# A change to a kernel

A Trainium2 kernel in Tile. Each change is traced through the code before it is run; then its result is given, and at the end why.

## The inputs

From the reference program:

~~~python
D_MODEL = 1024
BATCH = 1
SEQ = 256
DEPTH = 1
D_MIX = D_MODEL
C_CONV = D_MIX // 4
C_POOL = D_MIX // 4
C_ATTN = D_MIX - C_CONV - C_POOL
DIFF_HEADS = 4
DIFF_HEAD_DIM = C_ATTN // (2 * DIFF_HEADS)
CONV_WIDTH = 31
POOL_WINDOWS = (2, 4, 8, 16)
POOL_GROUP = C_POOL // len(POOL_WINDOWS)
N_IN = 2 * C_CONV + C_POOL + 3 * C_ATTN
N_EXPERT_GROUPS = 4
EXPERTS_PER_GROUP = 4
N_EXPERTS = N_EXPERT_GROUPS * EXPERTS_PER_GROUP
D_EXPERT = D_MODEL // 4
MOE_TOP_K = 2
ATTN_BLOCK = 128
NORM_EPS = 1e-6
DEPTH_2 = 2
HEAD_DIM = 64
A_Q_HEADS = 8
A_KV_HEADS = 2
WINDOW = 128
B_HEADS = 8
WIN_ROWS = 8
WIN_COLS = 16
QCOLS = 16
KCOLS = QCOLS + WIN_COLS
C_Q_HEADS = 8
C_KV_HEADS = 2
A_Q = A_Q_HEADS * HEAD_DIM
A_KV = A_KV_HEADS * HEAD_DIM
B_W = B_HEADS * HEAD_DIM
C_Q = C_Q_HEADS * HEAD_DIM
C_KV = C_KV_HEADS * HEAD_DIM
BRANCH_WIDTH = A_Q
N_BRANCH = 3
IN_SIZES = (A_Q, A_KV, A_KV, B_W, B_W, B_W, C_Q, C_KV, C_KV, N_BRANCH * D_MODEL)
D_FF = 2816
META = 16
BLOCK = 128
def setup_inputs(seed=0):
    out = dict(first_inputs(seed))
    for name, value in second_inputs(seed + 1).items():
        if name != "x":
            out[name + "_2"] = value
    return out
def setup_inputs(seed=0):
    import zlib
    import numpy as np
    out = dict(_drawn_inputs(seed))
    spreads = {}
    factors = {'conv_b': 3.695,
     'conv_ln_g': 4.726,
     'conv_ln_b': 7.047,
     'conv_pw_b': 3.74,
     'pool_scale': 3.844,
     'q_norm_g': 4.844,
     'k_norm_g': 4.341,
     'router_g_b': 8.0,
     'router_e_b': 8.0,
     'ffn1_norm_2': 6.122,
     'mix_norm_2': 8.0,
     'sink_a_2': 8.0,
     'rpb_b_2': 6.469,
     'qnorm_c_2': 8.0,
     'knorm_c_2': 8.0,
     'ffn2_norm_2': 6.295,
     'final_norm_2': 2.726}
    for name, (base, spread) in spreads.items():
        noise = np.random.default_rng([zlib.crc32(name.encode()), seed]).standard_normal(out[name].shape)
        drawn = base * np.exp(spread * noise) if base else spread * noise
        out[name] = __import__('jax').numpy.asarray(drawn.astype(out[name].dtype))
    for name, factor in factors.items():
        out[name] = (out[name] * factor).astype(out[name].dtype)
    return out
~~~

## The kernel

This version passes the check below. Parts that the changes do not touch are left out, as marked.

~~~python
from contextlib import ExitStack
import numpy as np
import concourse.bass as bass
from concourse import mybir
F32 = mybir.dt.float32
F32R = mybir.dt.float32r
I32 = mybir.dt.int32
AF = mybir.ActivationFunctionType
ALU = mybir.AluOpType
AX = mybir.AxisListType
PSUM = bass.MemoryType.PSUM
D = 1024
KC = 8
S = 256
META = 16
T = S + META
# ... lines 17 to 22 left out
HD = 64
RSQRT_MAGIC = float(0x5F3759DF)
LAM_INIT = 0.8 - 0.6 * float(np.exp(0.0))
# ... lines 26 to 28 left out
def order(ms, kc, first):
    out = [(k, m) for k in range(kc) for m in ms[:first]]
    for m in ms[first:]:
        out += [(k, m) for k in range(kc)]
    return out
FFN_IN_MS = [m for c in range(FC) for m in (c, FC + c)]
Z_MS = (
    [("ka", 0), ("qa", 0), ("va", 0), ("qa", 1), ("qa", 2), ("qa", 3)]
    + [(n, i) for i in range(4) for n in ("kb", "qb", "vb")]
    + [("g", m) for m in range(4)]
    + [("kc", 0), ("qc", 0), ("qc", 1), ("qc", 2), ("qc", 3), ("vc", 0)]
    + [("g", m) for m in range(4, 24)]
# ... lines 41 to 46 stand in the diff
        out += [("in", e)] if e < 16 else []
        out += [("down", e - 1)] if e else []
    return out
def z_columns():
    pair = lambda o, i: np.concatenate([np.arange(o + 64 * h, o + 64 * h + 64) for h in (i, i + 4)])
    run = lambda o, i: np.arange(o + 128 * i, o + 128 * i + 128)
    qa, ka, va, qb, kb, vb, qc, kc, vc, g = np.cumsum([0, 512, 128, 128, 512, 512, 512, 512, 128, 128])
    out = []
    for n, i in Z_MS:
        if n in ("qa", "qc"):
            out.append(pair(qa if n == "qa" else qc, i))
        else:
# ... lines 59 to 65 stand in the diff
    return out
def section_starts():
    out, t = {}, 0
    for n, c in sections():
# ... lines 70 to 73 left out
def cut(w, plan, rows=None, cols=None):
    kc, nm = w.shape[0] // 128, w.shape[1] // 128
    t = w.reshape(kc, 128, nm, 128).transpose(0, 2, 1, 3)
    return t[[k for k, m in plan], [m for k, m in plan]]
def lay_stream(i):
    st = section_starts()
    n_units = -(-st["end"] // UNIT)
    out = np.zeros((n_units, 128, UNIT, 128), np.float32)
    def put(name, tiles):
        t0, o = st[name], 0
        while o < len(tiles):
            u, s = divmod(t0 + o, UNIT)
            n = min(UNIT - s, len(tiles) - o)
            out[u, :, s:s + n] = tiles[o:o + n].transpose(1, 0, 2)
            o += n
    w1 = i["w_in"][0]
    plan = order(range(14), KC, 4)
    put("w1a", cut(w1, [(k, W1_COL[m]) for k, m in plan]))
    put("w1v", cut(w1, [(k, m) for k in range(KC) for m in range(14, 18)]))
    put("pw", cut(i["conv_pw_w"][0], order(range(2), 2, 0)))
    pool = np.zeros((2, 128, 128), np.float32)
    for g in range(4):
# ... lines 96 to 102 stand in the diff
            w = np.concatenate([i["w_gate"][0, e], i["w_up"][0, e]], 1)
            parts.append(cut(w, [(k, m) for k in range(KC) for m in range(4)]))
        else:
            parts.append(cut(i["w_down"][0, e], [(f, m) for f in range(2) for m in range(8)]))
    put("moe", np.concatenate(parts))
    cols = np.concatenate(z_columns())
    hp = np.concatenate([np.arange(64 * h, 64 * h + 64) for c in range(4) for h in (c, c + 4)])
    for l in range(2):
        for f in (1, 2):
            put(f"f{f}i{l}", cut(i[f"ffn{f}_w_in_2"][l], order(FFN_IN_MS, KC, 4)))
            put(f"f{f}o{l}", cut(i[f"ffn{f}_w_out_2"][l], order(range(8), FC, 0)))
        put(f"z{l}", cut(i["w_in_2"][l][:, cols], order(range(len(Z_MS)), KC, 4)))
# ... lines 115 to 125 left out
def lay_params(i):
    parts, at = [], 0
    def add(name, a):
        nonlocal at
        PARAMS[name] = (at, a.shape[1])
        parts.append(a)
        at += a.shape[1]
# ... lines 133 to 149 left out
    lam = np.zeros((128, 4), np.float32)
# ... lines 151 to 166 left out
def shared_tables():
    out = {}
    def add(name, a):
        out[name] = np.asarray(a)
# ... lines 171 to 204 left out
    half = np.zeros((128, 2))
# ... lines 206 to 212 left out
    sel = np.zeros((10, 5, 128))
# ... lines 214 to 218 left out
def block1_tables():
# ... lines 220 to 222 left out
        for qc in range(2):
# ... lines 224 to 229 left out
    sel = np.zeros((16, 8, 128))
    for c in range(8):
        for r in range(2):
            sel[2 * c + r, c, 64 * r:64 * r + 64] = 1
    out["sel"] = sel.reshape(16, 1024)
    return out
def moe_tables():
    return {
        "down": np.broadcast_to(np.arange(N_GROUPS, 0, -1)[None], (128, N_GROUPS)),
# ... lines 239 to 245 stand in the diff
    for _name, _a in _set.items():
        TABLES[_name] = (_at, _a.shape[1])
        _at += _a.shape[1]
def lay_tables(which):
    out = np.zeros((128, sum(a.shape[1] for a in TABLE_SETS[which].values())), np.float32)
    for name, a in TABLE_SETS[which].items():
        o, n = TABLES[name]
        out[:a.shape[0], o:o + n] = a
    return out
class Stream:
    def __init__(self, nc, src, first, last, wraw, wh, wl, depth, ahead):
        self.nc, self.src, self.depth, self.ahead = nc, src, depth, ahead
        self.wraw, self.wh, self.wl = wraw, wh, wl
# ... lines 259 to 261 left out
        self.raw, self.parts = {}, {}
    def load_to(self, n):
        while self.loaded < n and self.loaded * UNIT < self.last:
            t = self.wraw.tile([128, UNIT * 128], F32, name="raw")
            self.nc.sync.dma_start(t, self.src[self.loaded])
            self.raw[self.loaded] = t
            self.loaded += 1
# ... lines 269 to 296 left out
class Weave:
    def __init__(self):
        self.now, self.due = 0, []
    def after(self, ticks, fn):
        self.due.append((self.now + ticks, fn))
# ... lines 302 to 309 left out
    def run(self, fill, events, first, last):
        done = 0
        for _ in fill:
            self.tick()
            if self.now >= first:
                want = len(events) * (self.now + 1 - first) / (last - first)
                while done < min(len(events), int(want)) and events[done]():
                    done += 1
        while done < len(events) or self.due:
            if done < len(events) and events[done]():
                done += 1
            self.tick()
class Kernel:
    def __init__(self, ctx, tc, a):
# ... lines 324 to 326 left out
        self.const = pool("const", 1)
        self.act = pool("act", 1)
        self.tmp = pool("tmp", 2)
        self.tiny = pool("tiny", 4)
        self.mm = pool("mm", 4, space=PSUM)
        self.ps = pool("ps", 1, space=PSUM)
        self.starts = section_starts()
        self.stream = Stream(self.nc, a["stream"], 0, self.starts["end"], pool("wraw", 4), pool("wh", 9), pool("wl", 8), 4, 6)
# ... lines 335 to 347 stand in the diff
            nc.vector.tensor_scalar(self.nsink[:, 9 * l + 8:9 * l + 9], self.param(f"sinkm{l}"), -1.0, None, op0=ALU.mult)
    def weight(self, t):
        h, l = self.stream.chunk(t // CHUNK)
        s = slice(t % CHUNK * 128, t % CHUNK * 128 + 128)
        return h[:, s], l[:, s]
    def weight4(self, t):
        return self.stream.chunk(t // CHUNK)
    def mm_w(self, out, xh, xl, wh, wl, start, stop):
        mm = self.nc.tensor.matmul
        mm(out, xl, wh, start=start, stop=False)
        mm(out, xh, wh, start=False, stop=False)
        mm(out, xh, wl, start=False, stop=stop)
    def mm3(self, out, t, xh, xl, start, stop):
        h, l = self.weight(t)
        mm = self.nc.tensor.matmul
# ... lines 363 to 375 stand in the diff
            seen[m] += 1
            if seen[m] == kc:
                evac(m, acc.pop(m))
                if not every:
                    yield m
            if every and (i + 1) % every == 0:
# ... lines 382 to 388 stand in the diff
    def rsqrt(self, src, shape, mul, name):
        v = self.nc.vector
        a = self.tiny.tile(shape, F32, name=name + "a", tag="rs_a")
        y = self.tiny.tile(shape, F32, name=name + "y", tag="rs_y")
        h = self.tiny.tile(shape, F32, name=name + "h", tag="rs_h")
        t = self.tiny.tile(shape, F32, name=name + "t", tag="rs_t")
        v.tensor_scalar(a, src, mul, EPS, op0=ALU.mult, op1=ALU.add)
        v.tensor_scalar(y.bitcast(I32), a.bitcast(I32), -0.5, RSQRT_MAGIC, op0=ALU.mult, op1=ALU.add)
        v.tensor_scalar(h, a, -0.5, None, op0=ALU.mult)
        for _ in range(3):
            v.tensor_mul(t, y, y)
            v.tensor_mul(t, t, h)
            v.scalar_tensor_tensor(y, t, 1.5, y, op0=ALU.add, op1=ALU.mult)
        return y
    def norm_chunk(self, k, n, gain):
# ... lines 404 to 406 left out
        xh, xl = self.cur
# ... lines 408 to 412 left out
    def square_chunk(self, k, n):
        nc = self.nc
        x = self.X[:, k, :n]
        if k == 0:
            self.sq = self.tmp.tile([128, T], F32, name="sqacc", bufs=1)[:, :n]
# ... lines 418 to 427 left out
            nc.tensor.matmul(p[:, j:j + 1], self.sq[:, c:c + 128], self.table("ones")[:, :1], start=True, stop=True)
        w = len(cuts)
        return self.rsqrt(p[:, :w], [128, w], 1.0 / D, "nr")
    def spread(self, y, n):
        nc = self.nc
        dg = self.tmp.tile([128, T], F32, name="dg", tag="sq1")
        ident = self.table("ident")
        for j in range(2):
            nc.vector.tensor_scalar(dg[:, 128 * j:128 * j + 128], ident, y[:, j:j + 1], None, op0=ALU.mult)
        if n > S:
            nc.vector.tensor_scalar(dg[:, S:T], ident[:, 112:128], y[:, 2:3], None, op0=ALU.mult)
        b = self.ps.tile([128, 512], F32, name="pb", tag="t", bufs=2)[:, :n]
        nc.tensor.matmul(b, self.table("ones"), dg[:, :n], start=True, stop=True)
        return b
    def norm_rows(self, n):
        self.rtok = self.norm_tok(n)
# ... lines 444 to 446 left out
    def new_parts(self):
        self.cur = tuple(self.act.tile([128, KC, T], F32R, name=n) for n in ("xh", "xl"))
    def ffn(self, f, l, n, gain, n_next):
        nc = self.nc
        xh, xl = self.cur
# ... lines 452 to 455 left out
        def evac(m, p):
# ... lines 457 to 459 left out
                g = self.tmp.tile([128, T], F32, name="t2")[:, :n]
# ... lines 461 to 470 left out
        for _ in self.linear(f"f{f}i{l}", order(FFN_IN_MS, KC, 4), KC, lambda k: xh[:, k, :n], lambda k: xl[:, k, :n], n, evac):
# ... lines 472 to 479 left out
        for _ in self.linear(f"f{f}o{l}", order(range(8), FC, 0), FC, lambda k: ah[:, k, :n], lambda k: al[:, k, :n], n, evac2):
            pass
    def block2(self, first=False):
        nc = self.nc
        with ExitStack() as ctx:
# ... lines 485 to 492 left out
            for l in range(2):
                n = T if l == 0 else S
                self.ffn(1, l, T, f"mix_norm{l}", T)
                Mixer(self, l, n, *self.cur).run(lambda k: self.norm_chunk(k, n, f"ffn2_norm{l}"))
                self.ffn(2, l, n, "ffn1_norm1" if l == 0 else None, n)
            rb = self.norm_rows(S)
            out = self.act.tile([128, KC, S], F32, name="out", tag="xh")
            for k in range(KC):
                nc.vector.scalar_tensor_tensor(out[:, k], self.X[:, k, :S], self.param("final_norm", k), rb,
# ... lines 502 to 504 left out
class Block1:
    def __init__(self, K):
        self.K, self.nc = K, K.nc
    def run(self):
# ... lines 509 to 519 stand in the diff
        return self.p1.tile(shape, dt, name=name)
# ... lines 521 to 541 stand in the diff
        nc.tensor.matmul(p[:, :2], K.table("ones"), self.prod, start=True, stop=True)
        e = self.one([128, 2], "lam_e")
        nc.scalar.activation(e, p[:, :2], AF.Exp)
        self.nlam = self.one([128, 1], "nlam")
        nc.vector.scalar_tensor_tensor(self.nlam, e[:, 1:2], -LAM_INIT, e[:, 0:1], op0=ALU.add, op1=ALU.subtract)
# ... lines 547 to 555 stand in the diff
        self.cv = [self.one([128, S], f"cv{c}") for c in range(2)]
# ... lines 557 to 572 stand in the diff
            h, l = K.weight4(t + 4 * k)
# ... lines 574 to 584 stand in the diff
        kind, i = W1_KIND[m]
        if kind == "a":
            self.av[i] = z = K.tmp.tile([128, T], F32, name="t3")[:, :S]
            nc.vector.scalar_tensor_tensor(z, p, 0.5, rb, op0=ALU.mult, op1=ALU.mult)
        elif kind == "ag":
# ... lines 590 to 596 stand in the diff
            nc.vector.tensor_mul(z[:, 16:], p, rb)
            self.pool_mix(i, z)
# ... lines 599 to 628 stand in the diff
        d = K.tmp.tile([128, T], F32, name="t4")[:, :S]
        cur, w = z, 1
        sums = []
        while w < (4 if c == 0 else 16):
            nxt = self.p2.tile([128, 16 + S], F32, name=f"win{w}", bufs=1)
            g.memset(nxt[:, :16], 0.0)
            g.tensor_add(nxt[:, 16:], cur[:, 16:], cur[:, 16 - w:16 + S - w])
            cur, w = nxt, 2 * w
            sums.append(nxt)
        inv = self.table("count")[:, S * c:S * c + S]
# ... lines 639 to 642 left out
        self.two(("pool", c), d)
    def two(self, key, x):
        K, nc = self.K, self.nc
        h = self.one([128, S], f"{key[0]}{key[1]}h", F32R)
        l = self.one([128, S], f"{key[0]}{key[1]}l", F32R)
        nc.scalar.activation(h, x, AF.Copy)
        nc.vector.tensor_sub(l, x, h.bitcast(F32))
        self.qk[key] = h, l
    def conv_steps(self):
        K, nc = self.K, self.nc
        for j in range(31):
            for c in range(2):
                y, u = self.cv[c], self.u[c][:, j:j + S]
                w = K.param("conv_w", 31 * c + j)
                if j == 0:
                    nc.vector.tensor_scalar(y, u, w, K.param("conv_b", c), op0=ALU.mult, op1=ALU.add)
                else:
                    nc.vector.scalar_tensor_tensor(y, u, w, y, op0=ALU.mult, op1=ALU.add)
# ... lines 661 to 688 stand in the diff
        nc.scalar.activation(h, p, AF.Identity, scale=scale, bias=bias)
        if isinstance(bias, float):
# ... lines 691 to 749 stand in the diff
        mx = K.tiny.tile([128, 2], F32, name="m")
        sm = K.tiny.tile([128, 2], F32, name="s")
        for m in range(2):
            nc.vector.tensor_tensor_reduce(out=P[:, m, :w], in0=sc[:, m, :w], in1=self.table(f"alibi{h}{qc}"), scale=-1.0,
# ... lines 754 to 759 stand in the diff
        nc.vector.tensor_scalar(P[:, 0, :w], P[:, 0, :w], r[:, 0:1], None, op0=ALU.mult)
        nc.vector.scalar_tensor_tensor(P[:, 0, :w], P[:, 1, :w], r[:, 1:2], P[:, 0, :w], op0=ALU.mult, op1=ALU.add)
        self.st[qc, h] = P
    def turn(self, qc, h):
        K, nc = self.K, self.nc
        P = self.st[qc, h]
        p = K.ps.tile([128, 512], F32, name="pt", tag="t", bufs=2)
        w = 128 * (qc + 1)
        for c in range(qc + 1):
            nc.tensor.transpose(p[:, 128 * c:128 * c + 128], P[:, 0, 128 * c:128 * c + 128], K.table("ident"))
        t = self.p2.tile([128, S], F32, name="PT1")
        nc.scalar.activation(t[:, :w], p[:, :w], AF.Copy)
        self.st[qc, h] = t
    def pv(self, qc, h):
        K, nc = self.K, self.nc
        t = self.st[qc, h]
        p = K.ps.tile([128, 512], F32, name="po", tag="t", bufs=2)
        for c in range(qc + 1):
            nc.tensor.matmul(p[:, :128], t[:, 128 * c:128 * c + 128], self.v[:, c, 128 * h:128 * h + 128], start=c == 0, stop=c == qc)
        if h == 0:
            self.osb = self.p2.tile([128, 4, 128], F32, name="osb")
            self.oss = self.p2.tile([128, 4], F32, name="oss")
        nc.vector.tensor_copy(self.osb[:, h], p[:, :128])
        j = K.tmp.tile([128, T], F32, name="t2")
        nc.scalar.activation(j[:, :128], p[:, :128], AF.Square, accum_out=self.oss[:, h:h + 1])
# ... lines 785 to 794 stand in the diff
        if k == 0:
            self.xg = self.pm.tile([128, KC, S], F32, name="xg")
        nc.vector.tensor_scalar(self.xg[:, k], K.X[:, k, :S], K.param("ffn_norm_g", k), None, op0=ALU.mult)
        K.square_chunk(k, S)
    def moe(self):
        K, nc = self.K, self.nc
        ident = K.table("ident")
        r = K.norm_tok(S)
        self.hh = self.one([128, 2, D], "hh", F32R)
        self.hlo = self.one([128, 2, D], "hlo", F32R)
        lg = K.ps.tile([128, 512], F32, name="lg", tag="t", bufs=2)
        for j in range(2):
            for k in range(KC):
                nc.tensor.matmul(lg[:, 20 * j:20 * j + 20], self.xg[:, k, 128 * j:128 * j + 128], self.rw[:, k], start=k == 0, stop=k == KC - 1)
        logits = self.one([128, 2, 20], "logits")
# ... lines 810 to 813 left out
                p = K.mm.tile([128, 512], F32, name="acc")
# ... lines 815 to 821 left out
        self.experts(after=lambda k: K.norm_chunk(k, T, "ffn1_norm0"))
    def first_max(self, x, w, name):
        K, nc = self.K, self.nc
# ... lines 825 to 840 left out
    def route(self, logits):
        K, nc = self.K, self.nc
# ... lines 843 to 858 left out
        tmp = t("tmp", [128, 2, 4])
# ... lines 860 to 879 left out
        o2, p2 = self.first_max(rest, 4, "e2")
# ... lines 881 to 889 left out
        v.tensor_tensor(o2, o2, bc(p2, 4), op=ALU.mult)
        v.tensor_add(self.gates, self.gates, o2)
        p = K.ps.tile([128, 512], F32, name="rk", tag="t", bufs=2)
        nc.tensor.matmul(p[:, 0:4], self.table("before"), self.oh[:, 0], start=True, stop=True)
        nc.tensor.matmul(p[:, 4:8], self.table("before"), self.oh[:, 1], start=True, stop=False)
        nc.tensor.matmul(p[:, 4:8], K.table("ones"), self.oh[:, 0], start=False, stop=True)
        for j in range(2):
            nc.tensor.matmul(p[:, 8:12], K.table("ones"), self.oh[:, j], start=j == 0, stop=j == 1)
# ... lines 898 to 905 left out
        K, nc = self.K, self.nc
# ... lines 907 to 918 left out
                p = K.mm.tile([128, 512], F32, name="acc")
# ... lines 920 to 928 left out
        p = K.ps.tile([128, 512], F32, name="pt", tag="t", bufs=2)
        for j in range(2):
            nc.tensor.transpose(p[:, 128 * j:128 * j + 128], ohf[:, j], K.table("ident"))
# ... lines 932 to 938 left out
    def gate_up(self, e, src, t):
        K, nc = self.K, self.nc
        (xh, xl), _, gw = src
        acc = K.mm.tile([128, 512], F32, name="acc")
# ... lines 943 to 950 left out
        K, nc = self.K, self.nc
        p = K.ps.tile([128, 512], F32, name="pt", tag="t", bufs=2)
        for f in range(2):
            nc.tensor.transpose(p[:, 128 * f:128 * f + 128], s[:, 128 * f:128 * f + 128], K.table("ident"))
# ... lines 955 to 960 left out
        K = self.K
# ... lines 962 to 968 left out
        K, nc = self.K, self.nc
# ... lines 970 to 986 left out
    def experts(self, base=0, after=lambda k: None):
        K = self.K
# ... lines 989 to 992 left out
        for e in range(17):
# ... lines 994 to 996 left out
            if pend is not None:
                pe, at, psrc = pend
                if pe % 4 == 0:
                    acc = K.ps.tile([128, 2, 512], F32, name="sc")
# ... lines 1001 to 1018 left out
        K, nc = self.K, self.nc
# ... lines 1020 to 1028 left out
class Mixer:
    def __init__(self, K, l, n, xh, xl):
        self.K, self.nc, self.l, self.n, self.xh, self.xl = K, K.nc, l, n, xh, xl
        self.final = set()
        self.z, self.bias, self.mp, self.mpm = {}, {}, {}, {}
    def run(self, after):
        K, nc, l, n = self.K, self.nc, self.l, self.n
        self.gates = K.big.tile([128, 24, T], F32, name="gates", tag="bigA")
        ob = K.big.tile([128, 24, T], F32R, name="ob", tag="bigB")
        self.oh, self.ol = ob[:, :12], ob[:, 12:]
        self.rb = K.norm_rows(T)
        self.ssq = None
        self.weave = Weave()
        self.after = self.weave.after
        first = 14 if n == T else 10
        self.weave.run(self.fillers(), self.events(), first, 2 * len(Z_MS) + 8)
        self.finish(after)
    def fillers(self):
        K = self.K
        width = lambda m: self.n if Z_MS[m][0] in ("qa", "qb", "qc", "g") else T
        yield from K.linear(f"z{self.l}", order(range(len(Z_MS)), KC, 4), KC, lambda k: self.xh[:, k], lambda k: self.xl[:, k],
                            width, self.evac, every=4)
        for b in range(2):
            yield from self.up(b)
    def evac(self, m, p):
        K, nc = self.K, self.nc
        kind, i = Z_MS[m]
# ... lines 1056 to 1062 left out
        if kind in ("qb", "kb"):
            z = K.kvb.tile([128, T], F32, name="z" + kind)
        elif kind in ("va", "vb", "vc"):
# ... lines 1066 to 1069 left out
        if kind in ("qa", "qb"):
# ... lines 1071 to 1074 left out
        if kind in ("qa", "ka"):
# ... lines 1076 to 1079 left out
        elif kind in ("vb", "va", "vc"):
            self.values(kind, i, z)
        elif kind in ("qb", "kb"):
            self.final.add((kind, i))
        else:
            s = K.tmp.tile([128, T], F32, name="t2")[:, :w]
# ... lines 1086 to 1088 left out
        K, nc = self.K, self.nc
# ... lines 1090 to 1103 left out
    def values(self, kind, i, z):
        K, nc = self.K, self.nc
# ... lines 1106 to 1110 left out
        ident = K.table("ident")
# ... lines 1112 to 1116 left out
            p = K.ps.tile([128, 512], F32, name="pv", tag="t", bufs=2)
# ... lines 1118 to 1120 left out
        def meta():
            p = K.ps.tile([128, 512], F32, name="pw", tag="t", bufs=2)
# ... lines 1123 to 1126 left out
    def head_squares(self, kind, i, s):
        K, nc = self.K, self.nc
        w = s.shape[1]
        if self.ssq is None:
            self.ssq = K.tiny.tile([128, 3, 10], F32, name="ssq")
# ... lines 1132 to 1134 left out
        p = K.ps.tile([128, 512], F32, name="ph", tag="t", bufs=2)
        cuts = [0, 128] if w == S else [0, 128, T - 128]
        for j, o in enumerate(cuts):
            nc.tensor.matmul(p[:, 2 * j:2 * j + 2], s[:, o:o + 128], K.table("half"), start=True, stop=True)
# ... lines 1139 to 1142 left out
    def norm_c(self):
        K, nc = self.K, self.nc
        y = K.rsqrt(self.ssq, [128, 3, 10], 1.0 / HD, "rc")
        yt = K.tmp.tile([10, T], F32, name="yt", bufs=1)
        def turn():
            p = K.ps.tile([128, 512], F32, name="pt", tag="t", bufs=2)
            for j in range(3):
                nc.tensor.transpose(p[:10, 128 * j:128 * j + 128], y[:, j], K.table("ident"))
            nc.scalar.activation(yt[:, :S], p[:10, :S], AF.Copy)
            nc.scalar.activation(yt[:, S:T], p[:10, S + 128 - META:S + 128], AF.Copy)
        def one(c):
            key = ("kc", 0) if c == 4 else ("qc", c)
            z = self.z[key]
            self.final.add(key)
            w = z.shape[1]
            self.rope(z, "C", "knorm" if c == 4 else "qnorm")
            b = K.ps.tile([128, 512], F32, name="pb", tag="t", bufs=2)[:, :w]
            nc.tensor.matmul(b, K.table("selC")[:10, 128 * c:128 * c + 128], yt[:, :w], start=True, stop=True)
            nc.vector.scalar_tensor_tensor(z, z, 1.0 if c == 4 else HD ** -0.5, b, op0=ALU.mult, op1=ALU.mult)
# ... lines 1162 to 1164 left out
    def events(self):
        self.pt = {}
        pairs = [(b, i) for b in range(3) for i in range(4)]
        out = []
        def step(f, *a):
            def event():
                if f == self.scores and not all(k in self.final for k in self.needs(*a)):
                    return False
                f(*a)
                return True
            out.append(event)
        order = []
# ... lines 1177 to 1199 left out
    def needs(self, b, i, qc):
        n = "abc"[b]
        ks = [("q" + n, j) for j in (range(4) if qc == 2 else [i])]
# ... lines 1203 to 1209 left out
    def softmax(self, sc, P, Pm, heads, keys=slice(0, T)):
        K, nc = self.K, self.nc
# ... lines 1212 to 1229 left out
        K, nc = self.K, self.nc
# ... lines 1231 to 1239 left out
        for h, _, _ in heads:
# ... lines 1241 to 1243 left out
    def scores(self, b, i, qc):
        K, nc, l = self.K, self.nc, self.l
        sc = K.ps.tile([128, 2, 512], F32, name="sc")
        P = K.soft.tile([128, 2, T], F32, name="P", bufs=3)
        Pm = K.soft.tile([128, 2, META], F32, name="Pm", bufs=4)
        nxt = self.next_unit.get((b, i, qc))
        if nxt and nxt[0] == 1 and nxt[2] < 2:
            self.bias[nxt] = K.soft.tile([128, 2, T], F32, name="bias")
            nc.sync.dma_start(self.bias[nxt], K.a["rpb"][l, nxt[1], nxt[2]])
        self.pt[b, i, qc] = P, Pm
        if qc == 2:
            qd = K.tmp.tile([128, 4, 32], F32, name="qd", bufs=1)
            nc.gpsimd.memset(qd, 0.0)
            for c in range(4):
                q, k, _ = self.qkv(b, c)
# ... lines 1259 to 1261 left out
            for c in range(4):
                q, k, _ = self.qkv(b, c)
# ... lines 1264 to 1269 left out
        q, k, _ = self.qkv(b, i)
# ... lines 1271 to 1275 left out
        elif b == 1:
            bias = self.bias[b, i, qc]
# ... lines 1278 to 1282 left out
        K, nc = self.K, self.nc
        ident = K.table("ident")
        P, _ = self.pt[b, i, qc]
        p = K.ps.tile([128, 512], F32, name="pt", tag="t", bufs=2)
# ... lines 1287 to 1294 left out
            p = K.ps.tile([128, 512], F32, name="pt", tag="t", bufs=2)
# ... lines 1296 to 1301 left out
        big, small = self.turned
# ... lines 1303 to 1306 left out
        self.pt[b, i] = big, small
    def turn_meta(self, b, i):
        K, nc = self.K, self.nc
        big, small = self.pt[b, i]
        p = K.ps.tile([128, 512], F32, name="pt", tag="t", bufs=2)
        for c in range(2):
            nc.tensor.transpose(p[:32, 128 * c:128 * c + 128], self.pt[b, i, c][1].rearrange("p h k -> p (h k)"), K.table("ident"))
# ... lines 1314 to 1317 left out
    def pv(self, b, i):
        K, nc, n = self.K, self.nc, self.n
        big, small = self.pt[b, i]
        v, vm = self.qkv(b, i)[2]
        o = K.ps.tile([128, 512], F32, name="po", tag="t", bufs=2)[:, :n]
        nc.tensor.matmul(o, vm, small[:, :n], start=True, stop=False)
        for c in range(2):
            for h in range(2):
                nc.tensor.matmul(o[64 * h:64 * h + 64], v[:, c, 64 * h:64 * h + 64], big[:, c, h, :n], start=False, stop=c == 1)
        j = 4 * b + i
        nc.scalar.activation(self.oh[:, j, :n], o, AF.Copy)
        nc.vector.tensor_sub(self.ol[:, j, :n], o, self.oh[:, j, :n].bitcast(F32))
    def up(self, b):
        K, nc, n = self.K, self.nc, self.n
# ... lines 1332 to 1348 left out
    def finish(self, after):
        K, nc, n = self.K, self.nc, self.n
        for _ in self.up(2):
            pass
        def evac(m, p):
            x = K.X[:, m, :n]
            nc.vector.scalar_tensor_tensor(x, p, 0.5, x, op0=ALU.mult, op1=ALU.add)
            after(m)
        for _ in K.linear(f"wo{self.l}", order(range(8), KC, 4), KC, lambda k: self.oh[:, k, :n],
                          lambda k: self.ol[:, k, :n], n, evac):
            pass
# ... lines 1360 to 1373 left out
        K = Kernel(ctx, tc, a)
# ... lines 1375 to 1391 left out
~~~

## The check

Each version is built for the chip and then run in the instruction-level simulator with its race detector on. The run must end, and the outputs must be finite and agree with the reference within bounds. A version can fail by a data race, a semaphore race, a deadlock, NaN or inf, wrong values, a read of memory that it has not written, or a refusal by the build. The simulator fills memory that was never written with NaN and refuses most reads of bytes that still belong to an earlier tile. Tile gives a tile its slot at its first write; tiles of one tag take their slots in the order in which the code first writes them, while other ready work may be reordered; a deadlock over slots is found when the kernel is built.

## Change 1, to the kernel above

~~~diff
--- before.py
+++ after.py
@@ -41,6 +41,7 @@
 )
 W1_KIND = ([("a", 0), ("ag", 0), ("a", 1), ("ag", 1)] + [(n, i) for i in range(4) for n in "qk"] + [("p", 0), ("p", 1)])
 W1_COL = [{"a": 0, "ag": 2, "p": 4, "q": 6, "k": 10}[n] + i for n, i in W1_KIND]
+W1_OUT = (2, 3, 4, 5, 6, 7, 0, 1)
 def moe_order():
     out = []
     for e in range(17):
@@ -59,7 +60,7 @@
             out.append(run({"ka": ka, "va": va, "qb": qb, "kb": kb, "vb": vb, "kc": kc, "vc": vc, "g": g}[n], i))
     return out
 def sections():
-    out = [("w1a", 14 * KC), ("w1v", 4 * KC), ("pw", 4), ("pool", 2), ("pad", 2), ("w1o", 64), ("moe", 16 * 48)]
+    out = [("w1a", 14 * KC), ("w1v", 4 * KC), ("pool", 2), ("pad", 2), ("w1o0", 8), ("pw", 4), ("w1o1", 56), ("moe", 16 * 48)]
     for l in range(2):
         out += [(f"f1i{l}", 2 * FC * KC), (f"f1o{l}", FC * KC), (f"z{l}", len(Z_MS) * KC), (f"br{l}", 96),
                 (f"wo{l}", 64), (f"f2i{l}", 2 * FC * KC), (f"f2o{l}", FC * KC)]
@@ -96,7 +97,9 @@
         o = 64 * (g % 2)
         pool[g // 2, o:o + 64, o:o + 64] = i["pool_w"][0, g]
     put("pool", pool)
-    put("w1o", cut(i["w_out"][0], order(range(4), KC, 4) + order(range(4, 8), KC, 4)))
+    out1 = cut(i["w_out"][0], [(k, 4 * g + m) for g in range(2) for k in W1_OUT for m in range(4)])
+    put("w1o0", out1[:8])
+    put("w1o1", out1[8:])
     parts = []
     for kind, e in moe_order():
         if kind == "in":
@@ -239,7 +242,10 @@
         "before": np.arange(128)[:, None] < np.arange(128)[None],
         "iota": np.broadcast_to(np.arange(128)[None], (128, 128)),
     }
-TABLE_SETS = {"tables": shared_tables(), "tables1": block1_tables(), "tablesm": moe_tables()}
+_all = shared_tables()
+_core = ("ident", "ones", "half")
+TABLE_SETS = {"core": {n: _all[n] for n in _core}, "tables": {n: a for n, a in _all.items() if n not in _core},
+              "tables1": block1_tables(), "tablesm": moe_tables()}
 TABLES = {}
 for _set in TABLE_SETS.values():
     _at = 0
@@ -335,13 +341,15 @@
     def setup(self):
         nc, a = self.nc, self.a
         self.tab = self.const.tile([128, a["tables"].shape[1]], F32, name="tab")
+        self.core = self.const.tile([128, a["core"].shape[1]], F32, name="core")
         self.par = self.const.tile([128, a["params"].shape[1]], F32, name="par")
         self.X = self.const.tile([128, KC, T], F32, name="X")
         self.nsink = self.const.tile([128, 18], F32, name="nsink")
         nc.sync.dma_start(self.par, a["params"])
-        nc.sync.dma_start(self.X[:, :, :S], a["x"])
-        nc.sync.dma_start(self.X[:, :, S:], a["meta"])
-        nc.scalar.dma_start(self.tab, a["tables"])
+        for k in range(0, KC, 2):
+            nc.sync.dma_start(self.X[:, k:k + 2, :S], a["x"][:, k:k + 2])
+        self.stream.load_to(1)
+        nc.sync.dma_start(self.core, a["core"])
         self.stream.load_to(4)
         for l in range(2):
             nc.vector.tensor_scalar(self.nsink[:, 9 * l:9 * l + 8], self.param(f"sink{l}", 0, 8), -1.0, None, op0=ALU.mult)
@@ -363,13 +371,14 @@
         mm(out, h, xl, start=start, stop=False)
         mm(out, h, xh, start=False, stop=False)
         mm(out, l, xh, start=False, stop=stop)
-    def linear(self, name, plan, kc, xh, xl, n, evac, at=0, every=0):
+    def linear(self, name, plan, kc, xh, xl, n, evac, at=0, every=0, bank=None):
         t = self.starts[name] + at
+        bank = bank or (lambda: self.mm.tile([128, T], F32, name="acc"))
         acc, seen = {}, {}
         for i, (k, m) in enumerate(plan):
             w = n(m) if callable(n) else n
             if m not in acc:
-                acc[m] = self.mm.tile([128, T], F32, name="acc")[:, :w]
+                acc[m] = bank()[:, :w]
                 seen[m] = 0
             self.mm3(acc[m], t, xh(k)[:, :w], xl(k)[:, :w], seen[m] == 0, seen[m] == kc - 1)
             t += 1
@@ -382,7 +391,7 @@
                 yield m
     def table(self, name):
         o, n = TABLES[name]
-        return self.tab[:, o:o + n]
+        return (self.core if name in TABLE_SETS["core"] else self.tab)[:, o:o + n]
     def param(self, name, j=0, n=1):
         o, _ = PARAMS[name]
         return self.par[:, o + j:o + j + n]
@@ -509,11 +518,12 @@
         K = self.K
         with K.tc.tile_pool(name="mo", bufs=1) as self.pm:
             with K.tc.tile_pool(name="b1", bufs=1) as self.p1, K.tc.tile_pool(name="b1d", bufs=2) as self.p2:
-                self.small()
+                self.weave = Weave()
+                self.after = self.weave.after
                 for k in range(KC):
                     K.norm_chunk(k, S, "attn_norm_g")
-                self.project()
-                self.attend()
+                self.small()
+                self.mixers()
             with K.tc.tile_pool(name="m1", bufs=1) as self.p1, K.tc.tile_pool(name="m2", bufs=2) as self.p2:
                 self.moe()
     def one(self, shape, name, dt=F32):
@@ -521,21 +531,25 @@
     def small(self):
         K, nc, a = self.K, self.nc, self.K.a
         self.tab = self.one([128, a["tables1"].shape[1]], "tab1")
-        nc.scalar.dma_start(self.tab, a["tables1"])
         self.rw = self.pm.tile([128, KC, 20], F32, name="rw")
         self.rbias = self.pm.tile([128, 20], F32, name="rbias")
         self.tabm = self.pm.tile([128, a["tablesm"].shape[1]], F32, name="tabm")
-        nc.scalar.dma_start(self.tabm, a["tablesm"])
-        nc.scalar.dma_start(self.rw, a["router_w"])
-        nc.scalar.dma_start(self.rbias, a["router_b"])
         prod = self.one([128, 2], "prod")
         for j in range(2):
-            nc.vector.tensor_mul(prod[:, j:j + 1], K.param("lambda", 2 * j), K.param("lambda", 2 * j + 1))
+            nc.gpsimd.tensor_mul(prod[:, j:j + 1], K.param("lambda", 2 * j), K.param("lambda", 2 * j + 1))
         self.prod = prod
         self.qg = self.one([128, 1], "qg")
-        nc.vector.tensor_scalar(self.qg, K.param("q_norm_g"), HD ** -0.5, None, op0=ALU.mult)
+        nc.gpsimd.tensor_scalar(self.qg, K.param("q_norm_g"), HD ** -0.5, None, op0=ALU.mult)
         self.sg = self.one([128, 1], "sg")
-        nc.vector.tensor_scalar(self.sg, K.param("attn_sub_norm_g"), 1.0 - LAM_INIT, None, op0=ALU.mult)
+        nc.gpsimd.tensor_scalar(self.sg, K.param("attn_sub_norm_g"), 1.0 - LAM_INIT, None, op0=ALU.mult)
+    def more_tables(self):
+        K, nc, a = self.K, self.nc, self.K.a
+        nc.sync.dma_start(self.tab, a["tables1"])
+        nc.sync.dma_start(self.tabm, a["tablesm"])
+        nc.sync.dma_start(self.rw, a["router_w"])
+        nc.sync.dma_start(self.rbias, a["router_b"])
+        nc.sync.dma_start(K.X[:, :, S:], a["meta"])
+        nc.sync.dma_start(K.tab, a["tables"])
     def lam(self):
         K, nc = self.K, self.nc
         p = K.ps.tile([128, 512], F32, name="pl", tag="t", bufs=2)
@@ -547,9 +561,8 @@
     def table(self, name):
         o, n = TABLES[name]
         return (self.tabm if name in TABLE_SETS["tablesm"] else self.tab)[:, o:o + n]
-    def project(self):
-        K, nc = self.K, self.nc
-        xh, xl = K.cur
+    def mixers(self):
+        K, nc = self.K, self.nc
         self.rb = K.norm_rows(S)
         self.rtok = K.rtok
         self.u = [self.one([128, 30 + S], f"u{c}") for c in range(2)]
@@ -557,16 +570,22 @@
         for c in range(2):
             nc.gpsimd.memset(self.u[c][:, :30], 0.0)
         self.mix = self.p1.tile([128, 2, KC, S], F32R, name="mix")
-        self.qk = {}
-        self.av = {}
+        self.qk, self.av, self.st = {}, {}, {}
+        self.final = set()
         self.ssq = self.one([128, 2, 16], "ssq1")
+        self.after(4, self.more_tables)
+        self.after(6, self.lam)
+        self.weave.run(self.fillers(), self.events(), 24, 48)
+        self.finish()
+    def fillers(self):
+        K = self.K
+        xh, xl = K.cur
+        plan = order(range(len(W1_KIND)), KC, 4)
         conv = self.conv_steps()
-        self.lam()
-        plan = order(range(len(W1_KIND)), KC, 4)
-        for m in K.linear("w1a", plan, KC, lambda k: xh[:, k, :S], lambda k: xl[:, k, :S], S, self.evac):
-            if m >= 3:
-                for _ in range(7):
-                    next(conv, None)
+        for i, _ in enumerate(K.linear("w1a", plan, KC, lambda k: xh[:, k], lambda k: xl[:, k], S, self.evac, every=4)):
+            yield
+            for _ in range(2 if i >= 8 else 0):
+                next(conv, None)
         acc = [K.mm.tile([128, 512], F32, name="acc") for _ in range(2)]
         t = K.starts["w1v"]
         for k in range(KC):
@@ -574,11 +593,47 @@
             for j in range(2):
                 s = slice(128 * j, 128 * j + 128)
                 K.mm_w(acc[j], xh[:, k, s], xl[:, k, s], h, l, k == 0, k == KC - 1)
+            yield
+            for _ in range(3):
+                next(conv, None)
         self.v = self.one([128, 2, 512], "v")
         for j in range(2):
-            nc.scalar.activation(self.v[:, j], acc[j], AF.Copy, scale=self.rtok[:, j:j + 1])
+            self.nc.scalar.activation(self.v[:, j], acc[j], AF.Copy, scale=self.rtok[:, j:j + 1])
+        self.final.add("v")
         for _ in conv:
             pass
+        self.after(3, lambda: None)
+        self.conv_norm()
+        for c in range(2):
+            h, l = self.qk["pool", c]
+            evac = lambda m, p: self.mixed(2 + c, p, scale=K.param("pool_scale", c))
+            yield from K.linear("pool", [(0, 0)], 1, lambda k: h, lambda k: l, S, evac, at=c)
+        yield from self.out_tiles(0, (2, 3))
+        while ("conv", 1) not in self.qk:
+            yield
+        yield
+        evac = lambda m, p: self.mixed(m, p, bias=K.param("conv_pw_b", m))
+        yield from K.linear("pw", order(range(2), 2, 0), 2, lambda k: self.qk["conv", k][0], lambda k: self.qk["conv", k][1], S, evac,
+                            bank=lambda: K.ps.tile([128, 512], F32, name="pc", tag="t", bufs=2))
+    def out_tiles(self, g, ks):
+        K = self.K
+        if ks[0] == W1_OUT[0]:
+            self.acc = [K.mm.tile([128, T], F32, name="acc")[:, :S] for _ in range(4)]
+        for k in ks:
+            j = 32 * g + 4 * W1_OUT.index(k)
+            t = K.starts["w1o0"] + j if j < 8 else K.starts["w1o1"] + j - 8
+            for m in range(4):
+                K.mm3(self.acc[m], t + m, self.mix[:, 0, k], self.mix[:, 1, k], k == W1_OUT[0], k == W1_OUT[-1])
+            yield k
+    def finish(self):
+        K, nc = self.K, self.nc
+        for g in range(2):
+            for _ in self.out_tiles(g, W1_OUT[2:] if g == 0 else W1_OUT):
+                pass
+            for m in range(4):
+                x = K.X[:, 4 * g + m, :S]
+                nc.vector.tensor_add(x, x, self.acc[m])
+                self.moe_chunk(4 * g + m)
     def evac(self, m, p):
         K, nc = self.K, self.nc
         rb = self.rb
@@ -590,7 +645,8 @@
             z = K.tmp.tile([128, T], F32, name="t1")[:, :S]
             nc.vector.tensor_mul(z, p, rb)
             nc.scalar.activation(z, z, AF.Tanh, scale=0.5)
-            nc.vector.scalar_tensor_tensor(self.u[i][:, 30:], z, 1.0, self.av.pop(i), op0=ALU.add, op1=ALU.mult)
+            a = self.av.pop(i)
+            self.after(1, lambda: nc.vector.scalar_tensor_tensor(self.u[i][:, 30:], z, 1.0, a, op0=ALU.add, op1=ALU.mult))
         elif kind == "p":
             z = self.p2.tile([128, 16 + S], F32, name="pin")
             nc.gpsimd.memset(z[:, :16], 0.0)
@@ -599,30 +655,39 @@
         else:
             z = self.one([128, S], f"z{kind}{i}")
             nc.vector.tensor_mul(z, p, rb)
-            c = 2 * i + (kind == "k")
+            self.qk[kind, i] = z
             s = K.tmp.tile([128, T], F32, name="t2")[:, :S]
             nc.scalar.activation(s, z, AF.Square)
-            q = K.ps.tile([128, 512], F32, name="ph", tag="t", bufs=2)
+            self.after(2, lambda: self.head_squares(kind, i, s))
+    def head_squares(self, kind, i, s):
+        K, nc = self.K, self.nc
+        c = 2 * i + (kind == "k")
+        q = K.ps.tile([128, 512], F32, name="ph", tag="t", bufs=2)
+        for j in range(2):
+            nc.tensor.matmul(q[:, 2 * j:2 * j + 2], s[:, 128 * j:128 * j + 128], K.table("half"), start=True, stop=True)
+        nc.vector.tensor_copy(self.ssq[:, :, 2 * c:2 * c + 2], q[:, :4].rearrange("p (j r) -> p j r", r=2))
+        if (kind, i) == ("k", 3):
+            self.norm_qk()
+    def norm_qk(self):
+        K, nc = self.K, self.nc
+        y = K.rsqrt(self.ssq, [128, 2, 16], 1.0 / HD, "rq")
+        yt = self.one([16, S], "yt1")
+        def turn():
+            p = K.ps.tile([128, 512], F32, name="pt", tag="t", bufs=2)
             for j in range(2):
-                nc.tensor.matmul(q[:, 2 * j:2 * j + 2], s[:, 128 * j:128 * j + 128], K.table("half"), start=True, stop=True)
-            nc.vector.tensor_copy(self.ssq[:, :, 2 * c:2 * c + 2], q[:, :4].rearrange("p (j r) -> p j r", r=2))
-            self.qk[kind, i] = z
-            if (kind, i) == ("k", 3):
-                self.norm_qk()
-    def norm_qk(self):
-        K, nc = self.K, self.nc
-        y = K.rsqrt(self.ssq, [128, 2, 16], 1.0 / HD, "rq")
-        p = K.ps.tile([128, 512], F32, name="pt", tag="t", bufs=2)
-        for j in range(2):
-            nc.tensor.transpose(p[:16, 128 * j:128 * j + 128], y[:, j], K.table("ident"))
-        yt = self.one([16, S], "yt1")
-        nc.scalar.activation(yt, p[:16, :S], AF.Copy)
-        for c in range(8):
-            i, kind = c // 2, "qk"[c % 2]
-            z = self.qk[kind, i]
-            b = K.ps.tile([128, 512], F32, name="pb", tag="t", bufs=2)[:, :S]
-            nc.tensor.matmul(b, self.table("sel")[:16, 128 * c:128 * c + 128], yt, start=True, stop=True)
-            nc.vector.scalar_tensor_tensor(z, z, self.qg if kind == "q" else K.param("k_norm_g"), b, op0=ALU.mult, op1=ALU.mult)
+                nc.tensor.transpose(p[:16, 128 * j:128 * j + 128], y[:, j], K.table("ident"))
+            nc.scalar.activation(yt, p[:16, :S], AF.Copy)
+        def one(i):
+            for kind in "qk":
+                c = 2 * i + (kind == "k")
+                z = self.qk[kind, i]
+                b = K.ps.tile([128, 512], F32, name="pb", tag="t", bufs=2)[:, :S]
+                nc.tensor.matmul(b, self.table("sel")[:16, 128 * c:128 * c + 128], yt, start=True, stop=True)
+                nc.vector.scalar_tensor_tensor(z, z, self.qg if kind == "q" else K.param("k_norm_g"), b, op0=ALU.mult, op1=ALU.mult)
+            self.final.add(i)
+        self.after(2, turn)
+        for i in range(4):
+            self.after(4 + i, lambda i=i: one(i))
     def pool_mix(self, c, z):
         K, nc = self.K, self.nc
         g = nc.gpsimd
@@ -661,28 +726,32 @@
                 yield
     def conv_norm(self):
         K, nc = self.K, self.nc
-        p = K.ps.tile([128, 512], F32, name="pm", tag="t", bufs=2)[:, :S]
-        for c in range(2):
-            nc.tensor.matmul(p, K.table("ones"), self.cv[c], start=c == 0, stop=c == 1)
-        yield
         sq = []
-        for c in range(2):
-            nc.vector.scalar_tensor_tensor(self.cv[c], p, -1.0 / 256, self.cv[c], op0=ALU.mult, op1=ALU.add)
-            s = K.tmp.tile([128, T], F32, name="t2")[:, :S]
-            nc.scalar.activation(s, self.cv[c], AF.Square)
-            sq.append(s)
-        p = K.ps.tile([128, 512], F32, name="pq", tag="t", bufs=2)
-        for j in range(2):
+        def mean():
+            p = K.ps.tile([128, 512], F32, name="pm", tag="t", bufs=2)[:, :S]
             for c in range(2):
-                nc.tensor.matmul(p[:, j:j + 1], sq[c][:, 128 * j:128 * j + 128], K.table("ones")[:, :1], start=c == 0, stop=c == 1)
-        y = K.rsqrt(p[:, :2], [128, 2], 1.0 / 256, "rl")
-        yield
-        b = K.spread(y, S)
-        for c in range(2):
-            nc.vector.scalar_tensor_tensor(self.cv[c], self.cv[c], K.param("conv_ln_g", c), b, op0=ALU.mult, op1=ALU.mult)
-            nc.scalar.activation(self.cv[c], self.cv[c], AF.Silu, bias=K.param("conv_ln_b", c))
-            self.two(("conv", c), self.cv[c])
-        yield
+                nc.tensor.matmul(p, K.table("ones"), self.cv[c], start=c == 0, stop=c == 1)
+            for c in range(2):
+                nc.vector.scalar_tensor_tensor(self.cv[c], p, -1.0 / 256, self.cv[c], op0=ALU.mult, op1=ALU.add)
+                s = self.p2.tile([128, S], F32, name="lnsq")
+                nc.scalar.activation(s, self.cv[c], AF.Square)
+                sq.append(s)
+        def var():
+            p = K.ps.tile([128, 512], F32, name="pq", tag="t", bufs=2)
+            for j in range(2):
+                for c in range(2):
+                    nc.tensor.matmul(p[:, j:j + 1], sq[c][:, 128 * j:128 * j + 128], K.table("ones")[:, :1], start=c == 0, stop=c == 1)
+            y = K.rsqrt(p[:, :2], [128, 2], 1.0 / 256, "rl")
+            self.after(2, lambda: scale(y))
+        def scale(y):
+            b = K.spread(y, S)
+            for c in range(2):
+                nc.vector.scalar_tensor_tensor(self.cv[c], self.cv[c], K.param("conv_ln_g", c), b, op0=ALU.mult, op1=ALU.mult)
+                nc.scalar.activation(self.cv[c], self.cv[c], AF.Silu, bias=K.param("conv_ln_b", c))
+            for c in range(2):
+                self.two(("conv", c), self.cv[c])
+        self.after(1, mean)
+        self.after(2, var)
     def mixed(self, m, p, cols=slice(0, S), scale=1.0, bias=0.0):
         K, nc = self.K, self.nc
         h, l = self.mix[:, 0, m, cols], self.mix[:, 1, m, cols]
@@ -691,59 +760,30 @@
             nc.vector.scalar_tensor_tensor(l, p, scale, h.bitcast(F32), op0=ALU.mult, op1=ALU.subtract)
         else:
             nc.vector.scalar_tensor_tensor(l, p, bias, h.bitcast(F32), op0=ALU.add, op1=ALU.subtract)
-    def pointwise(self):
-        K = self.K
-        evac = lambda m, p: self.mixed(m, p, bias=K.param("conv_pw_b", m))
-        yield from K.linear("pw", order(range(2), 2, 0), 2, lambda k: self.qk["conv", k][0], lambda k: self.qk["conv", k][1], S, evac)
-        for c in range(2):
-            h, l = self.qk["pool", c]
-            evac = lambda m, p: self.mixed(2 + c, p, scale=K.param("pool_scale", c))
-            yield from K.linear("pool", [(0, 0)], 1, lambda k: h, lambda k: l, S, evac, at=c)
-    def attend(self):
+    def events(self):
         units = [(qc, h) for qc in range(2) for h in range(4)]
-        fill = self.fillers()
-        self.st = {}
-        n = len(units)
-        for s in range(n + 2):
-            if s < n:
-                self.scores(*units[s])
-            if 0 <= s - 1 < n:
-                self.turn(*units[s - 1])
-            if 0 <= s - 2 < n:
-                self.pv(*units[s - 2])
-            next(fill, None)
-        for _ in fill:
-            pass
-        self.finish()
-    def fillers(self):
-        yield from self.conv_norm()
-        yield from self.pointwise()
-        yield from self.out_tiles(0, 0, 4)
-    def out_tiles(self, g, k0, k1):
-        K = self.K
-        if k0 == 0:
-            self.acc = [K.mm.tile([128, T], F32, name="acc")[:, :S] for _ in range(4)]
-        t = K.starts["w1o"] + 32 * g + 4 * k0
-        for k in range(k0, k1):
-            for m in range(4):
-                K.mm3(self.acc[m], t, self.mix[:, 0, k], self.mix[:, 1, k], k == 0, k == KC - 1)
-                t += 1
-            yield k
-    def finish(self):
-        K, nc = self.K, self.nc
-        for g in range(2):
-            for _ in self.out_tiles(g, 4 if g == 0 else 0, KC):
-                pass
-            for m in range(4):
-                x = K.X[:, 4 * g + m, :S]
-                nc.vector.tensor_add(x, x, self.acc[m])
-                self.moe_chunk(4 * g + m)
+        out = []
+        def step(f, *a):
+            def event():
+                if f == self.scores and a[1] not in self.final or f == self.pv and "v" not in self.final:
+                    return False
+                f(*a)
+                return True
+            out.append(event)
+        for s in range(len(units) + 3):
+            if s < len(units):
+                step(self.scores, *units[s])
+            if 0 <= s - 2 < len(units):
+                step(self.turn, *units[s - 2])
+            if 0 <= s - 3 < len(units):
+                step(self.pv, *units[s - 3])
+        return out
     def scores(self, qc, h):
         K, nc = self.K, self.nc
         w = 128 * (qc + 1)
         q, k = self.qk["q", h], self.qk["k", h]
         sc = K.ps.tile([128, 2, 512], F32, name="sc")
-        P = self.p2.tile([128, 2, S], F32, name="P1")
+        P = self.p2.tile([128, 2, S], F32, name="P1", bufs=3)
         for m in range(2):
             p = slice(64 * m, 64 * m + 64)
             nc.tensor.matmul(sc[:, m, :w], q[p, 128 * qc:128 * qc + 128], k[p, :w], start=True, stop=True)
@@ -754,6 +794,9 @@
                                            scalar=BIG, op0=ALU.add, op1=ALU.min, accum_out=mx[:, m:m + 1])
         for m in range(2):
             nc.scalar.activation(P[:, m, :w], P[:, m, :w], AF.Exp, scale=-1.0, bias=mx[:, m:m + 1], accum_out=sm[:, m:m + 1])
+        self.after(1, lambda: self.combine(qc, h, P, sm, w))
+    def combine(self, qc, h, P, sm, w):
+        K, nc = self.K, self.nc
         r = K.tiny.tile([128, 2], F32, name="r")
         nc.vector.reciprocal(r, sm)
         nc.vector.tensor_mul(r[:, 1:2], r[:, 1:2], self.nlam)
@@ -785,10 +828,15 @@
         if h < 3:
             return
         y = K.rsqrt(self.oss, [128, 4], 1.0 / 128, "ro")
+        osb = self.osb
+        for h in range(4):
+            nc.vector.tensor_scalar(osb[:, h], osb[:, h], y[:, h:h + 1], None, op0=ALU.mult)
+        self.after(2, lambda: self.turn_back(qc, osb))
+    def turn_back(self, qc, osb):
+        K, nc = self.K, self.nc
         p = K.ps.tile([128, 512], F32, name="pt", tag="t", bufs=2)
         for h in range(4):
-            nc.vector.tensor_scalar(self.osb[:, h], self.osb[:, h], y[:, h:h + 1], None, op0=ALU.mult)
-            nc.tensor.transpose(p[:, 128 * h:128 * h + 128], self.osb[:, h], K.table("ident"))
+            nc.tensor.transpose(p[:, 128 * h:128 * h + 128], osb[:, h], K.table("ident"))
         self.mixed(slice(4, 8), p.rearrange("p (h q) -> p h q", h=4), cols=slice(128 * qc, 128 * qc + 128), scale=self.sg)
     def moe_chunk(self, k):
         K, nc = self.K, self.nc
~~~

### Trace

1. Hunks in order.
- `W1_OUT` is added; `sections()` becomes pool, pad, `w1o0` 8, `pw` 4, `w1o1` 56; `lay_stream` cuts `w_out` in that order.
- Tables split into "core" (ident, ones, half) and the rest.
- `setup`: tile `core`, X loaded by channel pairs; meta and `tab` loads move out.
- `linear` gains `bank`; `table` picks core or tab.
- `run`/`small`: order changed, three operations go to gpsimd, loads move to `more_tables`.
- `mixers`/`fillers`/`out_tiles`/`finish` replace `project`/`attend`, driven by a `Weave`.
- `evac`, `head_squares`, `norm_qk`, `conv_norm`, `combine`, `turn_back` become deferred; `lnsq` is new in b1d, `P1` has 3 buffers.

2. Stream layout. Old offsets after `w1v` (144): 4+2+2+64 = 72, so moe starts at 216. New: 2+2+8+4+56 = 72, moe still at 216. `w1o0` is 148..155, `pw` 156..159, `w1o1` 160..215. Use order in `fillers`: pool 144,145; `out_tiles(0, (2, 3))` 148..155; `pw` 156..159; then 160 on. It rises monotonically, as a stream needs.

3. Do index and tile agree in `out_tiles`? The cut lists `(k, 4 * g + m)` for g, then k in `W1_OUT`, then m, so position is 32g + 4·index(k) + m. `j = 32 * g + 4 * W1_OUT.index(k)`: k=2 gives 0, k=3 gives 4, both under 8. k=4 gives 8, hence `w1o1`+0. k=1, g=1 gives 60, `w1o1`+52, with m=3 at 55, the last of 56. Start is k==2 and stop is k==1, the first and last of `W1_OUT`; `finish` passes (4,5,6,7,0,1) for g=0 without a fresh allocation, since `ks[0]` is 4. This agrees.

4. Tables. Who writes each before its first read? `norm_tok` and `spread` read ones and ident, now in `core`, loaded in `setup`. `lam` reads ones, `head_squares` reads half, transposes read ident: all core. `count`, `sel` and `alibi` come from `tables1`, loaded at tick 4; their first reads are after tick 24. The meta columns of X are loaded at tick 4; before then block 1 uses `:S` only, and T columns come first in `experts(after=... norm_chunk(k, T, ...))`. `TABLES` offsets restart at 0 per set, and `_core` names are removed from "tables". The lines creating the `core` input are left out.

5. New gpsimd operands: `prod`, `qg`, `sg` and `K.param` are all SBUF [128,1] columns, so the PSUM ban in the Trainium skill (PSUM — Partial Sum Buffer) is not touched. `par` is written by the first DMA in `setup`.

6. Tick count. `w1a` has 14·8 = 112 tiles, `every=4`, so 28 advances. Tiles 28..31 finish m = 0..3 at advance 8 (enumerate i=7). The deferred write of `u[i]` is `after(1)`, so it is traced in that tick, or the following one at the latest. `conv` steps start after the yield of i=8, so reads of `u` follow in either case. Conv steps: 20 advances × 2 = 40, then 8 × 3 = 24, against 62; `for _ in conv` closes any rest. `t1` and `t3` hold two tiles each with two buffers.

7. Does `s` (tag t2, two buffers) live too long? q/k outputs finish every 2 advances; `after(2, head_squares)` fires in the tick before the next q/k evacuation. The last, k3, finishes at advance 24 (now=23) and is read at 25. `pv` also takes t2, but waits for "v" at advance 37. No overlap. `norm_qk` fires at 25 with all eight `ssq` pairs written, `turn` at 27, `one(0..3)` at 29..32; `yt1` is written before `sel` uses it.

8. Event list of 24: S0 S1 S2 T0 S3 T1 P0 S4 T2 P1 S5 T3 P2 S6 T4 P3 S7 T5 P4 T6 P5 T7 P6 P7. `want` is now−23. S0 runs at 29, S1 at 30, S2 and T0 at 31, S3 and T1 at 32. P0 is blocked until "v" is added at advance 37.
Can a turn come before its `combine`? `combine` is one tick after scores. At now=37, want is 14, so P0, S4, T2, P1, S5, T3, P2, S6 run together. T2 and T3 belong to scores of ticks 31 and 32, already combined. T4 runs at 38, after the tick that combines S4, S5 and S6. In the draining loop one event goes per tick. Every T has its P from `self.st`.

9. Slots in that burst. `P1`, 3 buffers: S3 needs T0, S4 needs T1, S5 needs T2, S6 needs T3, S7 needs T4; each precedes it in the list. `sm`: S4, S5, S6 hold three of 4 until tick 38. `PT1`, 2 buffers: T2 needs P0, T3 needs P1, T4 needs P2, T5 needs P3, T6 needs P4, T7 needs P5; all precede. `osb`: one per qc, two buffers, and `turn_back` keeps its own reference. No slot cycle appears. `sc` is emptied inside `scores`.

10. `rs_y`, 4 buffers: rtok is 0, rq 1, rl 2, ro 3, ro 4. The last ro comes after `self.v` read rtok at advance 37.

11. PSUM. mm has 4 banks, ps has 2 for t and 2 for sc: 8. `w1v` takes two mm banks, released by the `self.v` copies. From advance 39 `self.acc` holds all four. Would the `pw` accumulators then wait forever? They use `bank=lambda: K.ps.tile(... tag="t", bufs=2)`, and the plan finishes each m before the next, with no yield inside an m, so they do not. Pool's accumulators come before the four. No t tile crosses a tick: `head_squares`, `turn`, `mean`, `var`, `scale` and `turn_back` each empty theirs before returning.
The two groups of `var` in one bank run one after the other, so a start clearing the bits harms no open group, as the Trainium skill's PSUM page describes.

12. Conv norm. `mean` at 37, `var` at 38, `scale` at 40. `lnsq` holds two tiles in two buffers. The `while ("conv", 1) not in self.qk` loop yields, so it ends: at advance 41 the key is present. `mixed` writes mix 0,1 from `pw`; mix 2,3 are written before `out_tiles(0, (2, 3))`; mix 4..7 from `turn_back`, both drained since `run` loops while `self.due`. `finish` reads afterwards.

13. Closures: `lambda i=i: one(i)` binds i; the pool lambdas are consumed inside their own `yield from`; `s`, `z` and `a` are locals per call. `self.final` holds 0..3 and "v"; `a[1]` is h. Precedence of `and`/`or` is as meant.

14. Space. Core moves 258 columns out of `tab`, nearly neutral. `lnsq` adds 2048 B and `P1` adds 2048 B. The total cannot be formed, UNIT and other pools being left out.

15. Weighing. The riskiest new access is the burst at tick 37, where turns follow scores whose `combine` is deferred; the offset of two in `step(self.turn, *units[s - 2])` together with the ticks 31, 32 closes it. Remaining doubt lies in the unseen `Weave.tick`, the unseen input list for `core` and about 4 KiB more of SBUF. The forecast is a pass.

Verdict before the run: it passes the check (chance of passing: 85 in 100).

### Result

The version passed the check.

## Why change 1 passed

A near version deadlocked:

~~~text
DeadlockException: Deadlock detected!
Tile raw_1249 (needed by I-1250, InstDMACopy from kernel.py::272) is waiting for a slot of tag 'raw' (without tag= or offset=, a tile's tag is its name) of pool 'wraw' (bufs=4); all of that tag's slots are held by raw_1022, raw_1080, raw_1108, raw_948.
Tile po_1160 (needed by I-1161, InstMatmult from kernel.py::821) is waiting for a slot of tag 't' of pool 'ps' (bufs=2); all of that tag's slots are held by po_1139, pt_1156.
Tile t2_1144 (needed by I-1145, InstActivation from kernel.py::827) is waiting for a slot of tag 't2' (without tag= or offset=, a tile's tag is its name) of pool 'tmp' (bufs=2); all of that tag's slots are held by t2_1134, t2_1137.
[cut]
~~~

From that version to this one:

~~~diff
--- before.py
+++ after.py
@@ -734,5 +734,5 @@
             for c in range(2):
                 nc.vector.scalar_tensor_tensor(self.cv[c], p, -1.0 / 256, self.cv[c], op0=ALU.mult, op1=ALU.add)
-                s = K.tmp.tile([128, T], F32, name="t2")[:, :S]
+                s = self.p2.tile([128, S], F32, name="lnsq")
                 nc.scalar.activation(s, self.cv[c], AF.Square)
                 sq.append(s)
~~~

The easiest place to break is between `self.after(1, mean)` and `self.after(2, var)`. `mean` fills two square tiles that only the matmuls of `var` read, one tick later. In that gap, at tick 37, the events release P0, P1 and P2, and each `pv` takes `j = K.tmp.tile([128, T], F32, name="t2")` from a tag of two slots. The line `s = self.p2.tile([128, S], F32, name="lnsq")` keeps the squares in a tag of their own.

The near version put them in `t2`. Its message shows most of the cycle, and the code gives the rest. `t2_1144`, likely the first `pv`'s `j`, waits for `t2_1134` and `t2_1137`, likely the two squares. Those are freed only by `var`, whose `pq` tile is of tag `t` and is written after `po_1160`. That tile waits for a slot held by `po_1139` or `pt_1156`. The square into `t2_1144` must still read `po_1139`. `pt_1156` is likely the tile of the `turn` between the two `pv` steps, whose copy on the Scalar engine is written after that square. The wait of `raw_1249` likely follows from it.

The rule comes from the builder's stated behaviour and the message: tiles of one tag are first written in code order, and a slot frees only after its tile's last use. With `lnsq`, `j` waits on no square, `po_1139` is emptied, and `pq` gets its slot.

On a chip. No chip run of this version is shown, and a pass in the simulator leaves that open.

The trace in hindsight. The forecast was right. Steps 8 and 12 hold the deciding facts: the burst of eight events at tick 37, `mean` at 37, `var` at 38, and "`lnsq` holds two tiles in two buffers". They were never joined. Step 9 tests `P1`, `sm`, `PT1` and `osb` for the burst but not `t2`, and step 15 names the turn after `combine` as riskiest, while the near run places the danger at the squares. Steps 4, 8 and 14 rest partly on left-out lines: the `core` input, `Weave.tick`, and the space total. The pass settles that this version builds and fits, and that the tick order is sound as simulated.

To carry over. When a computation is split into deferred steps, list every tile it keeps from one step to the next, and check whether work issued in between takes the same tag and also holds a PSUM slot that the later step needs.
